# A change to a kernel

A Trainium2 kernel in Tile. Each change is traced through the code before it is run; then its result is given, and at the end why.

## The inputs

From the reference program:

~~~python
D_MODEL = 1024
BATCH = 1
SEQ = 1024
DEPTH = 2
GRID_W = 64
N_HEADS = 16
N_KV_HEADS = 4
HEAD_DIM = D_MODEL // N_HEADS
GROUP = N_HEADS // N_KV_HEADS
Q_BLOCK = 128
ROPE_THETA = 10000.0
ATTN_QKV = N_HEADS * HEAD_DIM + 2 * N_KV_HEADS * HEAD_DIM
GLA_HEADS = 4
GLA_DK = D_MODEL // 2 // GLA_HEADS
GLA_DV = D_MODEL // GLA_HEADS
GLA_QK = GLA_HEADS * GLA_DK
GLA_V = GLA_HEADS * GLA_DV
GATE_RANK = 16
GATE_TAU = 16.0
GLA_CHUNK = 64
GLA_IN = 2 * GLA_QK + 2 * GLA_V + 2 * GATE_RANK
D_FF = 4 * D_MODEL
N_MIXERS = 2
N_ATTN = (DEPTH + 1) // 2
N_GLA = DEPTH // 2
EPS = 1e-6
kernel_name = 'hybrid_gqa_axialrope_bigla_sqrelu'
_drawn_inputs = setup_inputs
def setup_inputs(seed: int = 0) -> dict:
    key = jax.random.key(seed)
    ks = jax.random.split(key, 16)
    nrm = lambda k, shape, fan_in: jax.random.normal(k, shape, jnp.float32) * (fan_in ** -0.5)
    gain = lambda k, shape: 1.0 + 0.05 * jax.random.normal(k, shape, jnp.float32)
    return {
        'x': jax.random.normal(ks[0], (BATCH, SEQ, D_MODEL), jnp.float32),
        'norm_mix': gain(ks[1], (DEPTH, D_MODEL)),
        'norm_mlp': gain(ks[2], (DEPTH, D_MODEL)),
        'attn_w_qkv': nrm(ks[3], (N_ATTN, D_MODEL, ATTN_QKV), D_MODEL),
        'attn_q_norm': gain(ks[4], (N_ATTN, HEAD_DIM)),
        'attn_k_norm': gain(ks[5], (N_ATTN, HEAD_DIM)),
        'attn_w_o': nrm(ks[6], (N_ATTN, N_HEADS * HEAD_DIM, D_MODEL), N_HEADS * HEAD_DIM),
        'gla_w_in': nrm(ks[7], (N_GLA, D_MODEL, GLA_IN), D_MODEL),
        'gla_w_gate_up': nrm(ks[8], (N_GLA, 2, GATE_RANK, GLA_QK), GATE_RANK),
        'gla_b_gate': 0.1 * jax.random.normal(ks[9], (N_GLA, 2, GLA_QK), jnp.float32),
        'gla_out_norm': gain(ks[10], (N_GLA, GLA_DV)),
        'gla_w_o': nrm(ks[11], (N_GLA, GLA_V, D_MODEL), GLA_V),
        'mlp_w_in': nrm(ks[12], (DEPTH, D_MODEL, D_FF), D_MODEL),
        'mlp_w_out': nrm(ks[13], (DEPTH, D_FF, D_MODEL), D_FF),
        'final_norm': gain(ks[14], (D_MODEL,)),
    }
def setup_inputs(seed=0):
    import zlib
    import numpy as np
    out = dict(_drawn_inputs(seed))
    spreads = {}
    factors = {'attn_q_norm': 8.0, 'attn_k_norm': 8.0, 'gla_b_gate': 3.001, 'gla_out_norm': 2.938}
    for name, (base, spread) in spreads.items():
        noise = np.random.default_rng([zlib.crc32(name.encode()), seed]).standard_normal(out[name].shape)
        drawn = base * np.exp(spread * noise) if base else spread * noise
        out[name] = __import__('jax').numpy.asarray(drawn.astype(out[name].dtype))
    for name, factor in factors.items():
        out[name] = (out[name] * factor).astype(out[name].dtype)
    return out
~~~

## The kernel

This version passes the check below. Parts that the changes do not touch are left out, as marked.

~~~python
# ... lines 1 to 5 stand in the diff
from concourse.masks import make_identity
F32 = mybir.dt.float32
F32R = mybir.dt.float32r
AF = mybir.ActivationFunctionType
ALU = mybir.AluOpType
AX = mybir.AxisListType
PSUM = bass.MemoryType.PSUM
DRAM = bass.MemoryType.DRAM
P = 128
D = 1024
S = 1024
KT = D // P
HN = S // 2
HALF = (slice(0, HN), slice(HN, S))
# ... lines 20 to 26 stand in the diff
C_MIX0, C_MLP0, C_MIX1, C_MLP1, C_FIN, C_QA, C_QB, C_KA, C_KB, C_OUT, NCOL = 0, 8, 16, 24, 32, 40, 41, 42, 43, 44, 46
def trunk_kernel(tc, xT, wqk, wv, wo, win0, wout0, gqk, gv, gvz, gr, gate, gwo, win1, wout1, cols, rope, cmat, yT):
    nc = tc.nc
    def pool_of(stack, name, bufs=1, side=None):
# ... lines 31 to 40 stand in the diff
        colt = const.tile([P, NCOL], F32, name="colt")
        nc.sync.dma_start(out=colt, in_=cols)
        gneg = const.tile([P, NCOL], F32, name="gneg")
        nc.vector.tensor_scalar_mul(gneg, colt, -0.5)
        ident = const.tile([P, P], F32, name="ident")
        make_identity(nc, ident)
        ones_f = const.tile([P, P], F32, name="ones_f")
        nc.vector.memset(ones_f, 1.0)
        ones = const.tile([P, P], F32R, name="ones")
        nc.scalar.copy(out=ones, in_=ones_f)
        epst = const.tile([P, 1], F32, name="epst")
        nc.vector.memset(epst, EPS)
        PS_BUFS = {"a": 4, "b": 2, "c": 2}
        def bank(tag):
            return psum.tile([P, HN], F32, tag=tag, name="ps_" + tag, bufs=PS_BUFS[tag])
        def split(hi, lo, src, leng=None):
# ... lines 57 to 63 stand in the diff
            wl = pl.tile([P, D], F32R, tag=tag + "l", name=tag + "l")
            split(wh[:, :n], wl[:, :n], raw[:, :n])
            return wh, wl
        def mm3(ps, wh, wl, xh, xl, start, stop):
            nc.tensor.matmul(ps, wh, xh, start=start, stop=False)
            nc.tensor.matmul(ps, wh, xl, start=False, stop=False)
            nc.tensor.matmul(ps, wl, xh, start=False, stop=stop)
        def proj(tag, w, x, half):
            ps = bank(tag)
            for k in range(KT):
                ks = slice(k * P, k * P + P)
                mm3(ps, w[0][:, ks], w[1][:, ks], x[0][k][half], x[1][k][half], k == 0, k == KT - 1)
            return ps
        def halves(n):
# ... lines 78 to 87 stand in the diff
            nc.vector.scalar_tensor_tensor(out=out, in0=t, scalar=-3.0, in1=r0, op0=ALU.add, op1=ALU.mult)
            return out
        class SumSquares:
# ... lines 91 to 110 stand in the diff
            def rms(self, n, out=None):
                return newton(self.total(ones), n, out)
        def gain_split(h, g, xh, xl, k, half, sums=None):
            xh[k][half] = big.tile([P, HN], F32R, tag="hi", name="xh")
            xl[k][half] = big.tile([P, HN], F32R, tag="lo", name="xl")
            gk = colt[:, g + k : g + k + 1]
            nc.scalar.activation(out=xh[k][half], in_=h, func=AF.Copy, scale=gk)
            if sums:
                sums.add(h)
            nc.vector.scalar_tensor_tensor(out=xl[k][half], in0=h, scalar=gk, in1=xh[k][half].bitcast(F32), op0=ALU.mult, op1=ALU.subtract)
        def by_token(r, half, rt):
            ps = bank("c")
            for i in range(4):
                nc.tensor.transpose(ps[:, i * P : i * P + P], r[:, i * P : i * P + P], ident)
            nc.scalar.activation(out=rt[:, half * 4 : half * 4 + 4], in_=ps.rearrange("p (a b) -> p a b", b=P)[:, :, 0], func=AF.Copy, scale=-0.5)
# ... lines 126 to 131 stand in the diff
            xh, xl, xr = halves(KT), halves(KT), halves(KT)
            rx = pool.tile([P, 2, HN], F32, name="rx")
            rx2 = pool.tile([P, 2, HN], F32, name="rx2")
            rt = const.tile([P, NCH], F32, name="rt")
            xstack = at.enter_context(ExitStack())
            xpool = pool_of(xstack, "xpool", 16)
            wk = [load_w(wqk[8])]
            for half in range(2):
                for k in range(KT):
                    xr[k][half] = xpool.tile([P, HN], F32, tag="xr", name="xr")
                    nc.sync.dma_start(out=xr[k][half], in_=xT[k][:, HALF[half]])
                if half == 0:
                    wk.append(load_w(wqk[9]))
            for half in range(2):
                for k in range(KT):
# ... lines 147 to 150 left out
            def x_squares(half):
                for k in range(KT):
                    xsums[half].add(xr[k][half], xr[k][half])
                xsums[half].parts(*[pool.tile([P, HN], F32R, tag=f"qo{2 * half + i}", name="xsq") for i in range(2)])
# ... lines 155 to 187 left out
            def load_q(h):
# ... lines 189 to 191 left out
                src, rows = q_dram[h // 4], slice((h % 4) * 32, (h % 4) * 32 + 32)
# ... lines 193 to 203 left out
            def max_end(h):
# ... lines 205 to 208 left out
                row = sp.tile([8, P], F32R, tag="row", name="row")
# ... lines 210 to 212 left out
            blk_f = pool.tile([P, HN], F32, tag="t2", name="blk_f")[:, :P]
            nc.sync.dma_start(out=blk_f, in_=rope[:, 2 * S :])
            nc.scalar.copy(out=blk, in_=blk_f)
            def qk_tile(t, w=None):
                w = w or [load_w(wqk[2 * t]), load_w(wqk[2 * t + 1])]
                ga, gb = (C_KA, C_KB) if t == 4 else (C_QA, C_QB)
                for half in range(2):
# ... lines 220 to 223 left out
                    sums = SumSquares(nc.vector)
# ... lines 225 to 237 left out
            def products(half, a, b):
                cc, ss = tabs[:, 0, HALF[half]], tabs[:, 1, HALF[half]]
                out = []
                for i, (u, v, op) in enumerate(((a, b, ALU.subtract), (b, a, ALU.add))):
                    t1 = pool.tile([P, HN], F32, tag=f"t1{i}", name="t1", bufs=2)
                    t2 = pool.tile([P, HN], F32, tag="t2", name="t2")
# ... lines 244 to 248 left out
            def rotate(t, half, sums, ab, out):
                sl = HALF[half]
# ... lines 251 to 254 left out
                for i, t1 in enumerate(out):
                    nc.vector.scalar_tensor_tensor(out=t1, in0=t1, scalar=(0.25 if t == 4 else 0.03125), in1=r, op0=ALU.mult, op1=ALU.mult)
                    hi = pool.tile([P, HN], F32R, tag=f"qo{i}", name="qoh")
                    lo = pool.tile([P, HN], F32R, tag=f"qo{2 + i}", name="qol")
                    split(hi, lo, t1)
                    dst = kv_dram if t == 4 else q_dram[t]
                    nc.sync.dma_start(out=dst[i, :, sl], in_=hi.bitcast(F32))
                    nc.sync.dma_start(out=dst[2 + i, :, sl], in_=lo.bitcast(F32))
            def v_tiles():
                for c in range(NCH):
                    if c == 1:
                        rope_end()
                        ph0.close()
# ... lines 268 to 271 left out
                            max_end(0)
                    ps = bank("a")
                    half, cs = c // 4, slice((c % 4) * P, (c % 4) * P + P)
                    for k in range(KT):
# ... lines 276 to 282 stand in the diff
                        nc.scalar.copy(out=va[:, c, i, ::2], in_=vf)
                        nc.gpsimd.tensor_tensor(out=vb[:, c, i, ::2], in0=vf, in1=va[:, c, i, ::2].bitcast(F32), op=ALU.subtract)
            qk_tile(4, wk)
            qk_tile(0, wq)
            fill = ones_f[:, None, :64].to_broadcast([P, NCH * 2, 64])
# ... lines 288 to 295 left out
            oh, ol = halves(KT), halves(KT)
            pp = pool_of(at, "pp", 4)
            qps.append(pool_of(at, "qp2", 2))
            queue = []
            def scores(h, half, c):
                g, cs, sl = h // 4, slice(c * P, c * P + P), HALF[half]
# ... lines 302 to 305 left out
                phh = pp.tile([P, HN], F32R, tag="ph", name="ph")
                pll = pp.tile([P, HN], F32R, tag="pl", name="pl")
# ... lines 308 to 313 left out
                (nc.vector if c % 2 == 0 else nc.gpsimd).tensor_tensor(out=pll, in0=p, in1=phh.bitcast(F32), op=ALU.subtract)
                queue.append((h, half, c, phh, pll))
            def values():
                h, half, c, phh, pll = queue.pop(0)
                g = h // 4
                if c == 0:
                    out_bank[0] = bank("c")
                po = out_bank[0]
                two = slice(g % 2, g % 2 + 2)
                mm3(po, va[:, c, g // 2, two].rearrange("p a d -> p (a d)"), vb[:, c, g // 2, two].rearrange("p a d -> p (a d)"),
                    phh, pll, c == 0, c == NCH - 1)
                if c < NCH - 1:
                    return
                if h % 2 == 0:
# ... lines 328 to 335 stand in the diff
                nc.scalar.activation(out=r0[srow], in_=r0[srow], func=AF.Exp, scale=-1.0)
                nc.vector.tensor_tensor(out=tt[srow], in0=po[srow], in1=r0[srow], op=ALU.mult)
                nc.vector.scalar_tensor_tensor(out=tt[orow], in0=tt[srow], scalar=-2.0, in1=r0[srow], op0=ALU.add, op1=ALU.mult)
                nc.vector.scalar_tensor_tensor(out=r0[orow], in0=po[orow], scalar=-1.0, in1=tt[orow], op0=ALU.mult, op1=ALU.mult)
                rows = bot if h % 2 else top_
                nc.scalar.copy(out=dst_h[rows], in_=r0[orow])
                src = r0
                if rows != orow:
                    nc.scalar.copy(out=tt[rows], in_=r0[orow])
                    src = tt
                nc.vector.tensor_tensor(out=dst_l[rows], in0=src[rows], in1=dst_h[rows].bitcast(F32), op=ALU.subtract)
            out_bank = [None]
            unit = 16
            for step in range(256):
                h = step // 16
                scores(h, step // 8 % 2, step % 8)
                while unit < min(256, step + LEAD):
# ... lines 353 to 360 left out
                    unit += 1
                if len(queue) > LAG:
                    values()
            while queue:
# ... lines 365 to 508 stand in the diff
            cm = gc.tile([P, 2 * P], F32, name="cm")
            nc.sync.dma_start(out=cm, in_=cmat)
            mask = cm[:, :P].bitcast(mybir.dt.uint32)
            diag = cm[:, P:]
            zt = gc.tile([98, S], F32R, name="zt")
            rt = gc.tile([P, NCH], F32, name="rt")
            nc.scalar.activation(out=zt[96:98].rearrange("p (a b) -> p a b", b=P), in_=ones_f[96:98, None].to_broadcast([2, NCH, P]), func=AF.Copy)
            def log_sigmoid(ps, out=None):
                e = g2.tile([P, HN], F32, tag="ls_e", name="ls_e")
                nc.scalar.activation(out=e, in_=ps, func=AF.Abs)
                nc.scalar.activation(out=e, in_=e, func=AF.Exp, scale=-1.0)
                nc.scalar.activation(out=e, in_=e, func=AF.Ln, bias=1.0)
                o = e if out is None else out
                four = (lambda t: t.rearrange("p (a b) -> p a b", b=P)) if len(o.shape) > 2 else (lambda t: t)
                nc.vector.scalar_tensor_tensor(out=o, in0=four(ps), scalar=0.0, in1=four(e), op0=ALU.min, op1=ALU.subtract)
                return o
            def in_proj(hd, late=None):
                first = hd == 0
# ... lines 527 to 549 left out
                mid = g1.tile([P, 2, 2, NCH], F32, tag="mid", name="mid")
# ... lines 551 to 624 left out
            def sweep_back(qt, kt, lg, v):
# ... lines 626 to 629 left out
                lg, ex, mid = lg
# ... lines 631 to 642 left out
                def weights(c):
# ... lines 644 to 657 left out
                def states(c):
                    st = state[0]
                    if c < NCH - 1:
                        nc.vector.tensor_scalar(out=sb_[:, c], in0=st, scalar1=ex[:, 1, c, 2:3], scalar2=None, op0=ALU.mult)
                    if c > 0:
                        pk = bank("a")
                        nc.tensor.matmul(pk[:, :256], kns.pop(c), v[:, c], start=True, stop=True)
                        n = g2.tile([P, 256], F32, tag="st", name="st")
                        nc.scalar.activation(out=n, in_=pk[:, :256], func=AF.Copy, scale=ex[:, 1, c, 0:1])
                        if st is not None:
                            nc.vector.scalar_tensor_tensor(out=n, in0=st, scalar=ex[:, 1, c, 1:2], in1=n, op0=ALU.mult, op1=ALU.add)
                        state[0] = n
                for i in range(NCH + 2):
                    for lag, step in ((0, decays), (1, weights), (2, states)):
# ... lines 672 to 674 left out
            def gate_out(hd, half, sr, po):
                sl = HALF[half]
                sums = SumSquares(nc.vector)
                for e in range(2):
# ... lines 679 to 685 stand in the diff
                        k = 2 * hd + e
                        gh[k][half] = big.tile([P, HN], F32R, tag="hi", name="og")
# ... lines 688 to 695 stand in the diff
            def sweep_out(hd, v, sr, qe, am, sb_, kf, ex):
                late, state, sfs = None, [None], {}
                def states(c):
                    st = state[0]
                    if c < NCH - 1:
                        pk = bank("c")
                        nc.tensor.matmul(pk[:, :256], kf[:, c], v[:, c], start=True, stop=True)
                    if st is not None:
                        sf = sfs[c] = g2.tile([P, 256], F32, tag="sf", name="sf")
                        nc.vector.tensor_scalar(out=sf, in0=st, scalar1=ex[:, 0, c, 0:1], scalar2=None, op0=ALU.mult)
                    if c < NCH - 1:
                        n = g2.tile([P, 256], F32, tag="stf", name="stf")
                        nc.scalar.activation(out=n, in_=pk[:, :256], func=AF.Copy, scale=ex[:, 0, c, 2:3])
                        if st is not None:
# ... lines 710 to 712 left out
                for half in range(2):
# ... lines 714 to 728 left out
                    late = partial(gate_out, hd, half, sr, po)
                return late
            cur = in_proj(0)
            late = None
            gh, gl = halves(KT), halves(KT)
            for hd in range(4):
# ... lines 735 to 743 left out
                late = sweep_out(hd, v, sr, *core)
# ... lines 745 to 749 left out
def _layout(inp):
# ... lines 751 to 753 left out
    def tiles(w):
# ... lines 755 to 764 left out
        for part in (0, 16):
            cq.append(np.concatenate([(4 * t + j) * 64 + dim + part for j in range(4)]))
    for part in (0, 16):
# ... lines 768 to 808 left out
_OUT = (KT, P, S)
def kernel(**inputs):
# ... lines 811 to 817 left out
    for name, a in _layout(inputs).items():
        arrays[f"in_{name}_dram"] = a
        args.append(nc.dram_tensor(f"in_{name}_dram", a.shape, _mybir.dt.from_np(a.dtype), kind="ExternalInput").ap())
    args.append(nc.dram_tensor("out_dram", _OUT, F32, kind="ExternalOutput").ap())
# ... lines 822 to 825 left out
~~~

## The check

Each version is built for the chip and then run in the instruction-level simulator with its race detector on. The run must end, and the outputs must be finite and agree with the reference within bounds. A version can fail by a data race, a semaphore race, a deadlock, NaN or inf, wrong values, a read of memory that it has not written, or a refusal by the build. The simulator fills memory that was never written with NaN and refuses most reads of bytes that still belong to an earlier tile. Tile gives a tile its slot at its first write; tiles of one tag take their slots in the order in which the code first writes them, while other ready work may be reordered; a deadlock over slots is found when the kernel is built.

## Change 1, to the kernel above

~~~diff
--- before.py
+++ after.py
@@ -1,5 +1,6 @@
 from contextlib import ExitStack
 from functools import partial
+from types import SimpleNamespace
 import concourse.bass as bass
 import concourse.tile as tile
 from concourse import mybir
@@ -20,7 +21,7 @@
 EPS = 1e-6
 FF = 4096
 NFT = FF // P
-FG = 2
+NPAIR = NFT // 2
 NCH = S // P
 LEAD = 22
 LAG = 3
@@ -31,10 +32,9 @@
         return stack.enter_context(tc.tile_pool(name=name, bufs=bufs, side=side, reuse_waits="tile"))
     with ExitStack() as top:
         const = pool_of(top, "const")
-        wraw = pool_of(top, "wraw", 2)
+        env = SimpleNamespace()
         wpool = pool_of(top, "wpool", 3)
         big = pool_of(top, "big", 16)
-        tmp = pool_of(top, "tmp")
         psum = top.enter_context(tc.tile_pool(name="psum", bufs=1, space=PSUM))
         dram = top.enter_context(tc.tile_pool(name="dram", bufs=1, space=DRAM))
         nc.scalar.preload_act_table_set("natural_log_exp_and_others")
@@ -57,7 +57,7 @@
             nc.scalar.copy(out=hi, in_=src)
             (leng or nc.vector).tensor_tensor(out=lo, in0=src, in1=hi.bitcast(F32), op=ALU.subtract)
         def load_w(src, pool=None, tag="w", n=D):
-            raw = wraw.tile([P, D], F32, tag="raw", name="raw")
+            raw = env.raw.tile([P, D], F32, tag="raw", name="raw")
             nc.sync.dma_start(out=raw[:, :n], in_=src)
             pl = pool or wpool
             wh = pl.tile([P, D], F32R, tag=tag + "h", name=tag + "h")
@@ -78,10 +78,10 @@
             return [[None, None] for _ in range(n)]
         def newton(x, n, out=None):
             w = x.shape[-1]
-            r0 = tmp.tile([P, HN], F32, tag="rs_r", name="rs_r")[:, :w]
+            r0 = env.tmp.tile([P, HN], F32, tag="rs_r", name="rs_r")[:, :w]
             nc.scalar.activation(out=r0, in_=x, func=AF.Ln, bias=epst, scale=1.0 / n)
             nc.scalar.activation(out=r0, in_=r0, func=AF.Exp, scale=-0.5)
-            t = tmp.tile([P, HN], F32, tag="rs_t", name="rs_t")[:, :w]
+            t = env.tmp.tile([P, HN], F32, tag="rs_t", name="rs_t")[:, :w]
             nc.vector.scalar_tensor_tensor(out=t, in0=r0, scalar=1.0 / n, in1=r0, op0=ALU.mult, op1=ALU.mult)
             nc.vector.scalar_tensor_tensor(out=t, in0=x, scalar=n * EPS, in1=t, op0=ALU.add, op1=ALU.mult)
             out = t if out is None else out
@@ -91,20 +91,20 @@
             def __init__(self, eng):
                 self.eng, self.acc = eng, None
             def add(self, part, sq=None):
-                sq = sq or tmp.tile([P, HN], F32, tag="sq", name="sq", bufs=2)[:, : part.shape[-1]]
+                sq = sq or env.tmp.tile([P, HN], F32, tag="sq", name="sq", bufs=2)[:, : part.shape[-1]]
                 nc.scalar.activation(out=sq, in_=part, func=AF.Square)
                 if self.acc is not None:
                     self.eng.tensor_tensor(out=sq, in0=self.acc, in1=sq, op=ALU.add)
                 self.acc = sq
             def parts(self, ah=None, al=None):
-                ah = ah or tmp.tile([P, HN], F32R, tag="sqh", name="sqh")
-                al = al or tmp.tile([P, HN], F32R, tag="sql", name="sql")
+                ah = ah or env.tmp.tile([P, HN], F32R, tag="sqh", name="sqh")
+                al = al or env.tmp.tile([P, HN], F32R, tag="sql", name="sql")
                 split(ah, al, self.acc)
                 self.acc = ah, al
-            def total(self, mat):
+            def total(self, mat, tag="c"):
                 if not isinstance(self.acc, tuple):
                     self.parts()
-                ps = bank("c")
+                ps = bank(tag)
                 nc.tensor.matmul(ps, mat, self.acc[0], start=True, stop=False)
                 nc.tensor.matmul(ps, mat, self.acc[1], start=False, stop=True)
                 return ps
@@ -126,6 +126,7 @@
         kv_dram = dram.tile([4, P, S], F32, name="kv_dram")
         q_dram = [dram.tile([4, P, S], F32, name=f"q_dram{t}") for t in range(4)]
         with ExitStack() as at:
+            env.raw, env.tmp = pool_of(at, "wraw", 2), pool_of(at, "tmp")
             right = at.enter_context(ExitStack())
             ph0 = at.enter_context(ExitStack())
             pool = pool_of(ph0, "ph0")
@@ -276,7 +277,7 @@
                         ns = slice((k % 4) * 256, (k % 4) * 256 + 256)
                         mm3(ps[:, :256], xh[k][half][:, cs], xl[k][half][:, cs], wvv[k // 4][0][:, ns], wvv[k // 4][1][:, ns], k == 0, k == KT - 1)
                     pv = ps[:, :256].rearrange("p (a b d) -> p a b d", a=2, b=2)
-                    vft = tmp.tile([P, HN], F32, tag="sq", name="vf", bufs=2)
+                    vft = env.tmp.tile([P, HN], F32, tag="sq", name="vf", bufs=2)
                     for i in range(2):
                         vf = vft[:, i * P : i * P + P].rearrange("p (a d) -> p a d", a=2)
                         nc.scalar.activation(out=vf, in_=pv[:, i], func=AF.Copy, scale=rt[:, c : c + 1])
@@ -328,8 +329,8 @@
                     oh[h // 2][half] = big.tile([P, HN], F32R, tag="hi", name="oh")
                     ol[h // 2][half] = big.tile([P, HN], F32R, tag="lo", name="ol")
                 dst_h, dst_l = oh[h // 2][half], ol[h // 2][half]
-                r0 = tmp.tile([P, HN], F32, tag="rs_r", name="r0")
-                tt = tmp.tile([P, HN], F32, tag="rs_t", name="tt")
+                r0 = env.tmp.tile([P, HN], F32, tag="rs_r", name="r0")
+                tt = env.tmp.tile([P, HN], F32, tag="rs_t", name="tt")
                 top_, bot = slice(0, 64), slice(64, P)
                 orow, srow = (bot, top_) if g % 2 else (top_, bot)
                 nc.scalar.activation(out=r0[srow], in_=po[srow], func=AF.Ln)
@@ -365,144 +366,346 @@
                 values()
             right.close()
         h_dram = dram.tile([KT, P, S], F32, name="h_dram")
-        def finish(hidden, todo, ht, hid, wout, nn, pool):
-            f0 = NFT - 4
-            ws = []
-            while todo:
-                f, half = todo.pop(0)
-                hidden(f, half)
-                if half == 1 and f < NFT - 1:
-                    ws.append([[w[:, :HN], w[:, HN:]] for w in load_w(wout[f], pool, "v")])
-            raw = wraw.tile([P, D], F32, tag="raw", name="raw")
-            nc.sync.dma_start(out=raw, in_=wout[NFT - 1])
-            ws.append([[big.tile([P, HN], F32R, tag=tag, name="wb") for _ in range(2)] for tag in ("hi", "lo")])
-            for i in range(2):
-                split(ws[3][0][i], ws[3][1][i], raw[:, HALF[i]])
-            def norm(half, sl, sums, sq, eng):
+        def mm_into(ps, parts, start):
+            for i, (wh, wl, xh, xl) in enumerate(parts):
+                nc.tensor.matmul(ps, wh, xh, start=start and i == 0, stop=False, skip_group_check=not start)
+                nc.tensor.matmul(ps, wh, xl, start=False, stop=False, skip_group_check=not start)
+                nc.tensor.matmul(ps, wl, xh, start=False, stop=i == len(parts) - 1, skip_group_check=not start)
+        class Weights:
+            def __init__(self, block, pool):
+                self.block, self.pool = block, pool
+                self.raw = {}
+                for rc in ("11", "12", "21", "22"):
+                    self.load(rc)
+            def load(self, rc):
+                self.raw[rc] = t = self.pool.tile([P, D], F32, tag="raw", name="raw")
+                nc.sync.dma_start(out=t.rearrange("p (i n) -> p i n", i=2), in_=self.block(int(rc[0]) - 1, int(rc[1]) - 1))
+            def factor(self, p):
+                raw = self.raw
+                if p == "P6":
+                    a11, a12, a21, a22 = (raw.pop(k) for k in ("11", "12", "21", "22"))
+                    nc.vector.tensor_tensor(out=a22, in0=a21, in1=a22, op=ALU.add)
+                    nc.vector.tensor_tensor(out=a21, in0=a11, in1=a21, op=ALU.subtract)
+                    nc.vector.tensor_tensor(out=a11, in0=a22, in1=a11, op=ALU.subtract)
+                    nc.vector.tensor_tensor(out=a12, in0=a12, in1=a11, op=ALU.subtract)
+                    raw.update(S1=a22, S2=a11, S3=a21, S4=a12)
+                    self.load("22")
+                src = raw[{"P1": "11", "P2": "12", "P3": "S4", "P4": "22", "P5": "S1", "P6": "S2", "P7": "S3"}[p]]
+                wh = wpool.tile([P, D], F32R, tag="wh", name="wh")
+                wl = wpool.tile([P, D], F32R, tag="wl", name="wl")
+                split(wh, wl, src)
+                return wh, wl
+        def relu_sq(t, src):
+            nc.scalar.activation(out=t, in_=src, func=AF.Relu)
+            nc.scalar.activation(out=t, in_=t, func=AF.Square)
+        B11, B21, B22, T1, T2, T3, T4 = range(7)
+        RIGHT = {"P1": B11, "P2": B21, "P3": B22, "P4": T4, "P5": T1, "P6": T2, "P7": T3}
+        def mlp_in(win, x, hx, hid, hid_dram):
+            blocks = win.rearrange("(j i a) p (b n) -> j a b p i n", i=2, a=2, b=2)
+            ngr = NPAIR // 2
+            weights, factors, alpha, beta, tiles = {}, {}, {}, {}, {}
+            def begin(g):
+                if g < ngr:
+                    weights[g] = Weights(lambda r, c: blocks[g, r, c], env.raw)
+            def prep(g, p):
+                factors[g, p] = weights[g].factor(p)
+            def store(g, i, what, t):
+                nc.sync.dma_start(out=hid_dram[what, 2 * g + i], in_=t)
+            def tile_of(g, nm):
+                pl = hx if g < 2 and nm == "s1" else hid
+                return pl.tile([P, HN], F32, tag="hx", name=nm)
+            def run(g, p):
+                wh, wl = factors.pop((g, p))
+                xs = x[RIGHT[p]]
+                if p == "P1":
+                    alpha[g] = [bank("a") for _ in range(2)]
+                if p in ("P2", "P5"):
+                    beta[g] = [bank("b") for _ in range(2)]
+                for i in range(2):
+                    ps = (alpha if p in ("P1", "P6", "P7", "P4") else beta)[g][i]
+                    parts = []
+                    for k in range(4):
+                        ks = slice(i * HN + k * P, i * HN + k * P + P)
+                        parts.append((wh[:, ks], wl[:, ks], xs[0][k], xs[1][k]))
+                    mm_into(ps, parts, p in ("P1", "P2", "P5"))
+                    t = tiles.setdefault((g, i), {})
+                    if p in ("P1", "P6", "P5"):
+                        nm = {"P1": "s1", "P6": "s2", "P5": "s5"}[p]
+                        t[nm] = tile_of(g, nm)
+                        nc.scalar.copy(out=t[nm], in_=ps)
+                    elif p in ("P2", "P7", "P3"):
+                        c = t[{"P2": "s1", "P7": "s5", "P3": "s2"}[p]]
+                        nc.vector.tensor_tensor(out=c, in0=ps, in1=c, op=ALU.add)
+                        relu_sq(c, c)
+                        if p == "P2":
+                            store(g, i, B11, c)
+                        elif p == "P7":
+                            store(g, i, B22, c)
+                        else:
+                            h11, h22 = t["s1"], t["s5"]
+                            t1 = tile_of(g, "t1")
+                            nc.vector.tensor_tensor(out=t1, in0=c, in1=h11, op=ALU.subtract)
+                            store(g, i, T1, t1)
+                            t["t2"] = t2 = tile_of(g, "t2")
+                            nc.vector.tensor_tensor(out=t2, in0=h22, in1=t1, op=ALU.subtract)
+                            store(g, i, T2, t2)
+                            nc.vector.tensor_tensor(out=c, in0=h22, in1=c, op=ALU.subtract)
+                            store(g, i, T3, c)
+                    else:
+                        c = tile_of(g, "h21")
+                        relu_sq(c, ps)
+                        store(g, i, B21, c)
+                        t4 = tile_of(g, "t4")
+                        nc.vector.tensor_tensor(out=t4, in0=c, in1=t["t2"], op=ALU.subtract)
+                        store(g, i, T4, t4)
+            rest = ("P6", "P5", "P7", "P3", "P4")
+            steps = [(g, p) for g in (0, 1) for p in ("P1", "P2")] + [(g, p) for g in (0, 1) for p in rest]
+            steps += [(g, p) for g in range(2, ngr) for p in ("P1", "P2") + rest]
+            return steps, begin, prep, run
+        def mlp_out(wout, hid_dram, ht, raw2, hst, done):
+            blocks = wout.rearrange("(j i a) p (b n) -> j a b p i n", i=2, a=2, b=2)
+            ngr = NPAIR // 4
+            weights, factors, alpha, beta, loads = {}, {}, {}, {}, {}
+            def begin(g):
+                if g < ngr:
+                    for sub in range(2):
+                        weights[g, sub] = Weights(partial(lambda j, r, c: blocks[j, c, r], 2 * g + sub), raw2 if sub else env.raw)
+            def load(g, p, sub):
+                loads[g, p, sub] = t = hst.tile([P, 2, HN], F32, tag="hst", name="hst")
+                j = 4 * g + 2 * sub
+                nc.sync.dma_start(out=t, in_=hid_dram[RIGHT[p], j : j + 2].rearrange("i p n -> p i n"))
+            def prep(g, p, sub):
+                t = loads.pop((g, p, sub))
+                w = weights[g, sub].factor(p)
+                xs = []
+                for i in range(2):
+                    hi = big.tile([P, HN], F32R, tag="hi", name="hh")
+                    lo = big.tile([P, HN], F32R, tag="lo", name="hl")
+                    split(hi, lo, t[:, i])
+                    xs.append((hi, lo))
+                factors[g, p, sub] = w, xs
+            def parts(f, m, sl=slice(0, HN)):
+                (wh, wl), xs = f
+                out = []
+                for i in range(2):
+                    ms = slice(i * HN + m * P, i * HN + m * P + P)
+                    out.append((wh[:, ms], wl[:, ms], xs[i][0][:, sl], xs[i][1][:, sl]))
+                return out
+            DST = {"P1": (0, 0), "P2": (0, 0), "P6": (0, 1), "P7": (4, 1), "P4": (4, 0), "P5": (4, 1), "P3": (0, 1)}
+            LAST = {"P2": 0, "P4": 0, "P5": 1, "P3": 1}
+            def run(g, p, sub):
+                if p == "P1" and sub == 0:
+                    alpha[g] = [bank("a") for _ in range(4)]
+                if p in ("P2", "P5") and sub == 0:
+                    beta[g] = [bank("b" if m < 2 else "c") for m in range(4)]
+                chain = (alpha if p in ("P1", "P6", "P7", "P4") else beta)[g]
+                start = p in ("P1", "P2", "P5")
+                row, half = DST[p]
+                def drain(m, sl=slice(0, HN)):
+                    h = ht[row + m][half][:, sl]
+                    nc.vector.tensor_tensor(out=h, in0=chain[m][:, sl], in1=h, op=ALU.add)
+                f = factors[g, p, sub]
+                if g == ngr - 1 and p == "P3" and done.quarters:
+                    if sub == 0:
+                        return
+                    for q in range(2):
+                        sl = slice(q * 256, q * 256 + 256)
+                        for m in range(4):
+                            mm_into(chain[m][:, sl], parts(factors[g, p, 0], m, sl) + parts(f, m, sl), False)
+                            drain(m, sl)
+                            done(m, half, sl)
+                    return
+                for m in range(4):
+                    mm_into(chain[m], parts(f, m), start and sub == 0)
+                    if sub:
+                        drain(m)
+                        if g == ngr - 1 and p in LAST:
+                            done(row + m, half)
+            steps = [(g, p, sub) for g in range(ngr) for p in ("P1", "P2", "P6", "P7", "P4", "P5", "P3") for sub in range(2)]
+            return steps, begin, load, prep, run
+        class Finish:
+            quarters = True
+            def __init__(self, ht, pool):
+                self.ht, self.pool, self.late = ht, pool, None
+                self.sums = SumSquares(nc.gpsimd)
+                self.seg = {}
+            def norm(self, half, sl, ps, eng):
                 n = sl.stop - sl.start
-                if sq is None:
-                    ps = sums.total(ones)
-                else:
-                    ps = bank("c")[:, :n]
-                    nc.tensor.matmul(ps, ones_f, sums.acc, start=True, stop=False)
-                    nc.tensor.matmul(ps, ones_f, sq, start=False, stop=True)
                 ro = newton(ps, D, wpool.tile([P, HN], F32, tag="ro", name="ro", bufs=2)[:, :n])
                 per = HN // n
                 for k0 in range(0, KT, per):
-                    y = nn.tile([P, HN], F32, tag=("xn", "r2")[k0 // per % 2], name="y", bufs=2)
+                    y = self.pool.tile([P, HN], F32, tag="y", name="y", bufs=2)
                     for i in range(per):
                         k = k0 + i
-                        h = ht[k][half][:, sl]
+                        h = self.ht[k][half][:, sl]
+                        if eng is nc.vector:
+                            eng.scalar_tensor_tensor(out=y[:, i * n : i * n + n], in0=h, scalar=gneg[:, C_FIN + k : C_FIN + k + 1], in1=ro, op0=ALU.mult, op1=ALU.mult)
+                            continue
                         nc.scalar.activation(out=h, in_=h, func=AF.Copy, scale=gneg[:, C_FIN + k : C_FIN + k + 1])
-                        eng[k].tensor_tensor(out=y[:, i * n : i * n + n], in0=h, in1=ro, op=ALU.mult)
+                        eng.tensor_tensor(out=y[:, i * n : i * n + n], in0=h, in1=ro, op=ALU.mult)
                     o = slice(half * HN + sl.start, half * HN + sl.stop)
-                    y = y.rearrange("p (a n) -> p a n", a=per)
-                    for i in range(0, per, 1 if k0 == 0 else per):
-                        j = i + 1 if k0 == 0 else per
-                        nc.sync.dma_start(out=yT[k0 + i : k0 + j, :, o].rearrange("a p n -> p a n"), in_=y[:, i:j])
-            late = None
-            for half, a, b in ((0, 0, HN), (1, 0, HN // 2), (1, HN // 2, HN)):
-                sl = slice(a, b)
-                sums = SumSquares(nc.vector)
-                for m in range(KT):
-                    if late and m == 2:
-                        late()
-                    ms = slice(m % 4 * P, m % 4 * P + P)
-                    ps = bank("a" if m % 3 < 2 else "b")[:, : b - a]
-                    for i in range(4):
-                        mm3(ps, ws[i][0][m // 4][:, ms], ws[i][1][m // 4][:, ms], hid[f0 + i][0][half][:, sl], hid[f0 + i][1][half][:, sl], i == 0, i == 3)
-                    h = ht[m][half][:, sl]
-                    nc.vector.tensor_tensor(out=h, in0=ps, in1=h, op=ALU.add)
-                    sq = None
-                    if b - a == HN:
-                        sums.add(h)
-                    elif m < KT - 1:
-                        sums.add(h, nn.tile([P, HN // 2], F32, tag="s2", name="sq", bufs=4))
-                    else:
-                        sq = nn.tile([P, HN // 2], F32, tag="s2", name="sq", bufs=4)
-                        nc.scalar.activation(out=sq, in_=h, func=AF.Square)
-                late = partial(norm, half, sl, sums, sq, [nc.vector] * KT if b == HN and half else [nc.gpsimd] * KT)
-            late()
+                    nc.sync.dma_start(out=yT[k0 : k0 + per, :, o].rearrange("a p n -> p a n"), in_=y.rearrange("p (a n) -> p a n", a=per))
+            def square(self, m, half, sl):
+                sq = self.pool.tile([P, HN // 2], F32, tag="s2", name="sq", bufs=5)
+                nc.scalar.activation(out=sq, in_=self.ht[m][half][:, sl], func=AF.Square)
+                return sq
+            def __call__(self, m, half, sl=None):
+                if half == 0:
+                    self.sums.add(self.ht[m][0])
+                    if m == KT - 1:
+                        self.norm(0, slice(0, HN), self.sums.total(ones, "a"), nc.gpsimd)
+                    return
+                if m >= 4:
+                    for q in range(2):
+                        s = slice(q * 256, q * 256 + 256)
+                        sq = self.square(m, 1, s)
+                        if m > 4:
+                            nc.gpsimd.tensor_tensor(out=sq, in0=self.seg[q], in1=sq, op=ALU.add)
+                        self.seg[q] = sq
+                    return
+                q = sl.start // 256
+                sq = self.square(m, 1, sl)
+                if m < 3:
+                    nc.vector.tensor_tensor(out=sq, in0=self.seg[q], in1=sq, op=ALU.add)
+                    self.seg[q] = sq
+                    return
+                ps = bank("a")[:, :256]
+                nc.tensor.matmul(ps, ones_f, self.seg[q], start=True, stop=False)
+                nc.tensor.matmul(ps, ones_f, sq, start=False, stop=True)
+                self.norm(1, sl, ps, nc.vector)
+        class Next:
+            quarters = False
+            def __init__(self, ht):
+                self.ht = ht
+                self.x = halves(KT), halves(KT)
+                self.sums = [SumSquares(nc.gpsimd) for _ in range(2)]
+                self.ro = [None, None]
+            def __call__(self, m, half, sl=None):
+                h = self.ht[m][half]
+                gain_split(h, C_MIX1, *self.x, m, half, self.sums[half])
+                nc.sync.dma_start(out=h_dram[m][:, HALF[half]], in_=h)
+            def norm_of(self, half):
+                self.ro[half] = self.sums[half].rms(D, wpool.tile([P, HN], F32, tag="ro", name="ro", bufs=2))
         def layer_rest(w, src, o, gcol, win, wout, last):
+            hid_dram = dram.tile([7, NPAIR, P, HN], F32, name=f"hid_dram{last}")
+            hm_dram = dram.tile([KT, P, S], F32, name=f"hm_dram{last}")
             with ExitStack() as ph:
-                nn = pool_of(ph, "nn")
-                hp = pool_of(ph, "hp")
-                pool = pool_of(ph, "mlpp", 3)
+                env.raw = pool_of(ph, "mraw", 6)
+                with ExitStack() as one:
+                    hx = pool_of(one, "hx", 4, side="right")
+                    mid = one.enter_context(ExitStack())
+                    hp = pool_of(mid, "hp", side="right")
+                    scratch = mid.enter_context(ExitStack())
+                    env.tmp = pool_of(scratch, "tmpr", side="right")
+                    big2 = pool_of(one, "big2", 8)
+                    ht = halves(KT)
+                    x = [([None] * 4, [None] * 4) for _ in range(7)]
+                    r = [None, None]
+                    def xsplit(what, k, t, pool):
+                        x[what][0][k] = pool.tile([P, HN], F32R, tag="hi", name="xh")
+                        x[what][1][k] = pool.tile([P, HN], F32R, tag="lo", name="xl")
+                        split(x[what][0][k], x[what][1][k], t)
+                    def mid_norm(half, sums):
+                        r[half] = sums.rms(D, wpool.tile([P, HN], F32, tag="ro", name="rm", bufs=2))
+                    def normed(k, half):
+                        t = ht[k][half]
+                        nc.vector.scalar_tensor_tensor(out=t, in0=t, scalar=gneg[:, gcol + k : gcol + k + 1], in1=r[half], op0=ALU.mult, op1=ALU.mult)
+                        return t
+                    todo = []
+                    for half in range(2):
+                        sums = SumSquares(nc.vector if half else nc.gpsimd)
+                        for m in range(KT):
+                            if half and m == 2:
+                                mid_norm(0, first)
+                                todo = list(range(KT))
+                            wm = load_w(w[m])
+                            xr = hx.tile([P, HN], F32, tag="hx", name="xr")
+                            nc.sync.dma_start(out=xr, in_=src[m][:, HALF[half]])
+                            ps = proj("b" if m % 4 == 0 else "a", wm, o, half)
+                            h = ht[m][half] = hp.tile([P, HN], F32, name=f"h{m}_{half}")
+                            nc.vector.tensor_tensor(out=h, in0=ps, in1=xr, op=ALU.add)
+                            sums.add(h)
+                            nc.sync.dma_start(out=hm_dram[m][:, HALF[half]], in_=h)
+                            for _ in range(2):
+                                if todo:
+                                    k = todo.pop(0)
+                                    xsplit(B11 if k < 4 else B21, k % 4, normed(k, 0), big2)
+                        first = sums
+                    hid_pool = []
+                    steps, begin, prep, run = mlp_in(win, x, hx, SimpleNamespace(tile=lambda *a, **k: hid_pool[0].tile(*a, **k)), hid_dram)
+                    begin(0)
+                    weights_ahead = iter(steps)
+                    prep(*next(weights_ahead))
+                    prep(*next(weights_ahead))
+                    mid_norm(1, first)
+                    ramp = iter(steps)
+                    begin(1)
+                    for _ in range(2):
+                        run(*next(ramp))
+                    for k in range(4):
+                        b11, b21, b12, b22 = ht[k][0], ht[4 + k][0], normed(k, 1), normed(4 + k, 1)
+                        nc.vector.tensor_tensor(out=b11, in0=b12, in1=b11, op=ALU.subtract)
+                        t2 = env.tmp.tile([P, HN], F32, tag="sq", name="t2", bufs=2)
+                        nc.vector.tensor_tensor(out=t2, in0=b22, in1=b11, op=ALU.subtract)
+                        xsplit(T2, k, t2, big)
+                        nc.vector.tensor_tensor(out=b21, in0=b21, in1=t2, op=ALU.subtract)
+                    for _ in range(2):
+                        prep(*next(weights_ahead))
+                        run(*next(ramp))
+                    for k in range(4):
+                        xsplit(T1, k, ht[k][0], big)
+                    for k in range(4):
+                        nc.vector.tensor_tensor(out=ht[k][1], in0=ht[4 + k][1], in1=ht[k][1], op=ALU.subtract)
+                        xsplit(T3, k, ht[k][1], big)
+                    for k in range(4):
+                        xsplit(B22, k, ht[4 + k][1], big)
+                    scratch.close()
+                    big3 = pool_of(one, "big3", 4)
+                    for k in range(4):
+                        xsplit(T4, k, ht[4 + k][0], big3)
+                    mid.close()
+                    hid_pool.append(pool_of(one, "hid", 16, side="right"))
+                    prep(*next(weights_ahead))
+                    for g, p in ramp:
+                        ahead = next(weights_ahead, None)
+                        if ahead:
+                            prep(*ahead)
+                        if p == "P6":
+                            begin(g + 1) if g else None
+                        run(g, p)
+                env.tmp = pool_of(ph, "tmp2", side="right")
+                hst = pool_of(ph, "hst", 3)
+                raw2 = pool_of(ph, "raw2", 6)
+                hp = pool_of(ph, "hacc", side="right")
                 ht = halves(KT)
-                x = halves(KT), halves(KT)
-                rm = [None, None]
-                def mid_norm(half, sums):
-                    rm[half] = sums.rms(D, wpool.tile([P, HN], F32, tag="ro", name="rm", bufs=2))
-                late = None
                 for half in range(2):
-                    sums = SumSquares(nc.vector if half else nc.gpsimd)
                     for m in range(KT):
-                        if late and m == 4:
-                            mid_norm(*late)
-                        wm = load_w(w[m])
-                        xr = nn.tile([P, HN], F32, tag="xn", name="xr", bufs=2)
-                        nc.sync.dma_start(out=xr, in_=src[m][:, HALF[half]])
-                        ps = proj("b" if m % 4 == 0 else "a", wm, o, half)
-                        h = ht[m][half] = hp.tile([P, HN], F32, name=f"h{m}_{half}")
-                        nc.vector.tensor_tensor(out=h, in0=ps, in1=xr, op=ALU.add)
-                        gain_split(h, gcol, *x, m, half, sums)
-                    late = half, sums
-                w1, hid = {}, {}
-                def hidden(f, half):
-                    if half == 0:
-                        w1[f] = load_w(win[f])
-                        hid[f] = [[], []]
-                    if last and f == NFT - 1:
-                        for i, tag in enumerate(("hi", "lo")):
-                            hid[f][i].append(big.tile([P, HN], F32R, tag=tag, name="hb"))
-                    elif half == 0:
-                        both = [pool.tile([P, S], F32R, tag=t, name=t) for t in ("hh", "hl")]
-                        hid[f] = [[t[:, sl] for sl in HALF] for t in both]
-                    ps = proj("a", w1[f], x, half)
-                    r = nn.tile([P, HN], F32, tag="xn", name="r", bufs=2)
-                    nc.vector.scalar_tensor_tensor(out=r, in0=ps, scalar=0.0, in1=rm[half], op0=ALU.max, op1=ALU.mult)
-                    sq = nn.tile([P, HN], F32, tag="r2", name="r2", bufs=2)
-                    nc.scalar.activation(out=sq, in_=r, func=AF.Square, scale=0.5)
-                    split(hid[f][0][half], hid[f][1][half], sq)
-                todo = [(0, 0), (1, 0), (2, 0), (0, 1), (1, 1), (2, 1)] + [(f, half) for f in range(3, NFT) for half in range(2)]
-                groups, f0 = [FG] * 14 if last else [FG] * 13 + [3, 3], 0
-                for fg in groups:
-                    while todo and todo[0][0] < f0 + fg or (f0 + fg - 1, 1) in todo:
-                        if late and todo[0] == (0, 1):
-                            mid_norm(*late)
-                            late = None
-                        hidden(*todo.pop(0))
-                    ws = [load_w(wout[f], pool, "v") for f in range(f0, f0 + fg)]
-                    final = f0 + fg == NFT
-                    if final:
-                        xo, ro = (halves(KT), halves(KT)), [None, None]
-                    for half in range(2):
-                        sl = HALF[half]
-                        sums = SumSquares(nc.gpsimd)
-                        for m in range(KT):
-                            ms = slice(m * P, m * P + P)
-                            ps = bank("a" if final and m % 3 < 2 else "b")
-                            for i in range(fg):
-                                mm3(ps, ws[i][0][:, ms], ws[i][1][:, ms], hid[f0 + i][0][half], hid[f0 + i][1][half], i == 0, i == fg - 1)
-                            h = ht[m][half]
-                            nc.vector.tensor_tensor(out=h, in0=ps, in1=h, op=ALU.add)
-                            if final:
-                                gain_split(h, C_MIX1, *xo, m, half, sums)
-                                nc.sync.dma_start(out=h_dram[m][:, sl], in_=h)
-                        if final and half == 0:
-                            sums.parts()
-                        early, late = late, sums
-                        def norm_of(half, sums):
-                            ro[half] = sums.rms(D, wpool.tile([P, HN], F32, tag="ro", name="ro", bufs=2))
-                    f0 += fg
+                        ht[m][half] = hp.tile([P, HN], F32, name=f"h{m}_{half}")
+                done = Finish(ht, pool_of(ph, "fin", side="right")) if last else Next(ht)
+                steps, begin, load, prep, run = mlp_out(wout, hid_dram, ht, raw2, hst, done)
+                begin(0)
+                for st in steps[:2]:
+                    load(*st)
+                for row, half in ((0, 0), (0, 1), (4, 1), (4, 0)):
+                    for m in range(row, row + 4):
+                        nc.sync.dma_start(out=ht[m][half], in_=hm_dram[m][:, HALF[half]])
+                prep(*steps[0])
+                for n, st in enumerate(steps):
+                    if n + 2 < len(steps):
+                        load(*steps[n + 2])
+                    if n + 1 < len(steps):
+                        prep(*steps[n + 1])
+                    if st[1:] == ("P6", 0):
+                        begin(st[0] + 1)
+                    run(*st)
                 if last:
-                    finish(hidden, todo, ht, hid, wout, nn, pool)
                     return
-                return xo, ro, [partial(norm_of, 0, early), partial(norm_of, 1, late)]
+                return done.x, done.ro, [partial(done.norm_of, half) for half in range(2)]
         x, rg, norms = layer_rest(wo, xT, (oh, ol), C_MLP0, win0, wout0, False)
         og_dram = dram.tile([2, KT, P, S], F32, name="og_dram")
         with ExitStack() as ph:
             xh, xl = x
+            env.raw, env.tmp = pool_of(ph, "wraw", 2), pool_of(ph, "tmp")
             g1 = pool_of(ph, "g1")
             gc = pool_of(ph, "gc")
             g2 = pool_of(ph, "g2", 2)
@@ -679,7 +882,7 @@
                     sums.add(po[e])
                 r = sums.rms(256)
                 for e in range(2):
-                    y = tmp.tile([P, HN], F32, tag="sq", name="y", bufs=2)
+                    y = env.tmp.tile([P, HN], F32, tag="sq", name="y", bufs=2)
                     nc.vector.scalar_tensor_tensor(out=y, in0=po[e], scalar=gneg[:, C_OUT + e : C_OUT + e + 1], in1=r, op0=ALU.mult, op1=ALU.mult)
                     nc.vector.tensor_tensor(out=y, in0=y, in1=sr[e][:, sl], op=ALU.mult)
                     if hd == 3:
@@ -688,8 +891,8 @@
                         gl[k][half] = big.tile([P, HN], F32R, tag="lo", name="og")
                         split(gh[k][half], gl[k][half], y)
                         continue
-                    yh = tmp.tile([P, HN], F32R, tag="sqh", name="yh")
-                    yl = tmp.tile([P, HN], F32R, tag="sql", name="yl")
+                    yh = env.tmp.tile([P, HN], F32R, tag="sqh", name="yh")
+                    yl = env.tmp.tile([P, HN], F32R, tag="sql", name="yl")
                     split(yh, yl, y)
                     nc.sync.dma_start(out=og_dram[0, 2 * hd + e, :, sl], in_=yh.bitcast(F32))
                     nc.sync.dma_start(out=og_dram[1, 2 * hd + e, :, sl], in_=yl.bitcast(F32))
~~~

### Trace

1. Hunks in order.
 - Imports, `NPAIR = 16`: names only.
 - `env` replaces the top-level pools `wraw` and `tmp`. `load_w`, `newton`, `SumSquares`, `vft`, `r0`/`tt` and `gate_out` now allocate from whichever pool `env.raw` or `env.tmp` names.
 - `total(mat, tag)`: a PSUM tag choice.
 - Attention opens its own `wraw` and `tmp` in `at`.
 - `finish` becomes `mm_into`, `Weights`, `mlp_in`, `mlp_out`, `Finish`, `Next`: seven-product block multiplication, PSUM tags a, b, c, DRAM `hid_dram` and `hm_dram`.
 - `layer_rest`: pools `mraw`, `hx`, `hp`, `tmpr`, `big2`, `big3`, `hid`, then `tmp2`, `hst`, `raw2`, `hacc`, `fin`. The removed block includes `if final and half == 0: sums.parts()`.
 - GLA opens a fresh `wraw` and `tmp`.

2. Algebra. `factor` gives a22=S1=A21+A22, a21=S3=A11-A21, a11=S2=S1-A11, a12=S4=A12-S2. The right side has T1=B12-B11, T2=B22-T1, T3=B22-B12, T4=B21-T2 (sign turned, so P4 is added). In `mlp_in`, alpha holds P1, +P6, +P7, +P4; beta holds P2, then P5, +P3. C11=s1+P2, C22=s5+U3, C12=s2+(P5+P3), C21=alpha. All four match. In `mlp_out`, `DST` adds U2 and P5+P3 to (0,1), U3 and P5 to (4,1), U3+P4 to (4,0), P1 and P2 to (0,0). Correct.

3. Indices. `"(j i a) p (b n)"` gives f=4j+2i+a. For win, a is the output parity and b the contraction half, so `ks = i*HN + k*P` is right. For wout, `blocks[j, c, r]` has a as contraction. The store goes to pair 2g+i; the load reads pairs 4g+2sub and the next, with weights j=2g+sub. Last trip g=3, sub=1: pairs 14 and 15, j=7. In range.

4. Sign of the norm. `newton` returns (1-3)·r0=-2·rsqrt and `gneg` is -0.5·gain, so `normed` is positive before Relu. Correct.

5. PSUM. Only P1, P2 and P5 start. P6 adds onto P1's columns, whose bits are set, as the Trainium skill's PSUM page describes for a matmul without `first_mm`. `mlp_in` holds alpha[0] and alpha[1], four "a" banks; beta takes two "b" in turn; g=2 takes alpha[0]'s banks after (0,P4). `mlp_out` uses four a, two b, two c; P5 takes its beta banks after the P2 drains. `Finish` takes "a" after alpha's P4 drains. It closes.

6. Weight slots, six per pool. `begin(0)` takes 4, `begin(1)` takes two and its "21" waits. Does that wait close a cycle with the reload of w0's "22", which is written later in the code? After prep(0,P6) S2 is free and w1 "21" enters; after (0,P5) S1 goes to w1 "22"; after (0,P7) S3 goes to the reload, needed only at (0,P4). No cycle. In `mlp_out`, 5 live plus the next group's loads drain in the same manner.

7. Other slots. Phase one: `s1` of g=0,1 fills `hx` (4). `hid` has 16 against 14 per group. `big2` holds B11 and B21 (8), `big` T2, T1, T3, B22 (16), `big3` T4 (4). In the last group of `Next`, x holds 12 "hi" after P5, plus four for P3, 16; the final x tiles wait for hh tiles whose matmuls do not need them. It closes.

8. Bytes per partition. Phase one after `scratch.close()`: wpool 28672, big 65536, mraw 24576, hx 8192, hp 32768, big2 32768, big3 16384 = 208896, visible const 1984: 210880. Phase two with `fin`: 28672+65536+24576+12288+12288+24576+32768+9216+1984 = 211904. The limit is about 208 KiB. Both fit on the printed lines.

9. `Finish` on the last layer. Half 0 sums rows 0–3 after P2 and 4–7 after P4, then `norm`. Half 1 keeps at most two running sums and new squares in five s2 slots. P3 defers sub 0 and uses both factors by quarters; both are kept (4 hi tiles, 2 wh). All reads have writers. Everything happens while `tmp2` is open.

10. `Next`. `gain_split(..., self.sums[half])` writes `sq` tiles from `env.tmp`, then `tmp2`, two slots. After P4, `sums[0].acc` is tile A. In P5, row 4 writes B. Row 5 writes C while B is its input and A is still wanted: three tiles against `bufs=2`. Who releases A? Its last reader is `split(ah, al, self.acc)` in `parts`, called from `norm_of(0)`. The old code called `sums.parts()` right after half 0; that call is gone.

11. Where does `norm_of(0)` run? `return done.x, done.ro, [partial(done.norm_of, half) ...]` leaves `with ExitStack() as ph`, so `tmp2` closes first. The GLA phase then rebinds `env.tmp` and calls the partials in lines left out. C, a tile of the MLP phase, therefore cannot have a slot until an instruction of the GLA phase reads A.

12. Could the scheduler run that read early? `split` needs only A and new `sqh` and `sql` tiles in the GLA `tmp`, whose left-side bytes belonged to MLP weight pools that drain without C. So the slot shortage alone is not a closed cycle if work may pass the pool boundary. The same kind of wait in `layer_rest`, half 1 m=1 against `mid_norm(0, first)` at m=2, stays inside one open pool and closes.

13. The difference is the closed pool. A and the half-1 sum are read after `tmp2` has given its bytes back. Releases depend on all accessors, so a tile placed over those bytes must wait for `norm_of`, while the closing pool still has C, and the adds behind it, unwritten. If GLA tiles reach that right-hand region before `norm_of`, or the close must finish its tiles first, neither side moves. GLA pool sizes and the call site are left out, so the outcome cannot be fully fixed.

14. Weighing. Algebra, indices, banks, weight slots and bytes hold. The one defect is that `Next` keeps `sq` accumulators across the closing of `tmp2`, three tiles in two slots, with the release lying in the next phase. The likeliest forecast is a slot deadlock found at the build; a refused read of released bytes is the alternative. If the closed pool is tolerated and its bytes stay untouched, the kernel passes.

Verdict before the run: it deadlocks (chance of passing: 42 in 100).

### Result

The version passed the check. It also gave the right result on a Trainium2 chip.

## Why change 1 passed

A near version was refused by the build:

~~~text
ValueError: Not enough space for pool "big3" with 16 kb per partition, max_allocated=0 in MemoryType.SB. There was 5.90625 kb per partition left
  Pool allocated at kernel.py:32
  line 1028, in kernel: trunk_kernel(tc, *args)
  line 33, in trunk_kernel: with ExitStack() as top:
~~~

From that version to this one:

~~~diff
--- before.py
+++ after.py
@@ -535,5 +535,5 @@
                 per = HN // n
                 for k0 in range(0, KT, per):
-                    y = self.pool.tile([P, HN], F32, tag="y", name="y", bufs=3)
+                    y = self.pool.tile([P, HN], F32, tag="y", name="y", bufs=2)
                     for i in range(per):
                         k = k0 + i
@@ -595,6 +595,7 @@
                     hx = pool_of(one, "hx", 4, side="right")
                     mid = one.enter_context(ExitStack())
-                    env.tmp = pool_of(mid, "tmpr", side="right")
                     hp = pool_of(mid, "hp", side="right")
+                    scratch = mid.enter_context(ExitStack())
+                    env.tmp = pool_of(scratch, "tmpr", side="right")
                     big2 = pool_of(one, "big2", 8)
                     ht = halves(KT)
@@ -659,11 +660,8 @@
                     for k in range(4):
                         xsplit(B22, k, ht[4 + k][1], big)
-                    t4 = [ht[4 + k][0] for k in range(4)]
-                    x4 = []
-                    for k in range(4):
-                        x4.append(t4[k])
+                    scratch.close()
                     big3 = pool_of(one, "big3", 4)
                     for k in range(4):
-                        xsplit(T4, k, x4[k], big3)
+                        xsplit(T4, k, ht[4 + k][0], big3)
                     mid.close()
                     hid_pool.append(pool_of(one, "hid", 16, side="right"))
~~~

The message names the place: SBUF in `layer_rest`, where `big3` opens. Before that, `wpool`, `big`, `mraw`, `hx`, `hp` and `big2` hold 192512 bytes and the visible constants about 1984. With `tmpr` (six tiles of 2048 bytes, 12288) that is 206784, leaving about 6.06 KiB of 208. The message reports 5.90625; printed lines do not explain the 160 bytes between. `big3` needs 16 KiB, so the near version is refused.

`scratch.close()` returns the 12 KiB: 5.90625 + 12 = 17.90625, so `big3` fits with 1.90625 KiB over. The stack order seems to matter, though no printed rule states it. `hp` now opens before `tmpr`, so `tmpr` is the last pool opened on the right and can close while `hp` stays open for `xsplit(T4, k, ht[4 + k][0], big3)`. Nothing printed needs `env.tmp` between the close and `tmp2`: the last use is the `t2` tile.

The cut to `bufs=2` for `y` likely matters too: with three, the second phase would be about 213952 bytes against about 212,800 (not run; the build stopped earlier).

The deciding rule, that all open pools must fit in a partition, comes from the message; the skill pages give the size of roughly 208 KiB usable.

The trace in hindsight. Step 13 went wrong: "If GLA tiles reach that right-hand region before `norm_of`, or the close must finish its tiles first, neither side moves." Both conditions were assumed. The printed `pool_of` passes `reuse_waits="tile"`, which points to waits per tile, not a drain of the whole pool. Steps 10 and 11 are right that the third `sq` tile needs the half-0 sum read by `norm_of`. Step 12 already had the way out: `split` needs only that sum and new `sqh`/`sql` tiles in the GLA `tmp`, opened on the left over bytes that were `mraw`. Those raw tiles are last read by `factor`; neither they nor the P3 matmuls and drains wait for a `sq` tile, so no cycle is visible. The build's actual order is not printed, so this is the likely account.

Step 8 was sound, but its 2112 spare bytes in phase one are 1952 by the message. By the printed lines the second phase with `fin` is tighter still, with about 900 bytes spare. Step 14 is false where it calls the `sq` accumulators a defect: its forecast of a slot deadlock, and its alternative of a refused read, rest on step 13 alone and fall with it.

To carry over. When a change opens and closes pools by phase, add up the open pools at each opening and check that what must close is last on its side. Before calling a slot shortage across a pool's end a deadlock, follow the releasing read to what it needs, its inputs and the slots of the tiles it first writes among them, and show that something there waits for the blocked tile.
